# A change to a kernel

A Trainium2 kernel in raw Bass. Each change is traced through the code before it is run; then its result is given, and at the end why.

## The inputs

From the reference program:

~~~python
D_MODEL = 1024
BATCH = 1
SEQ = 256
DEPTH = 2
CTX_LEN = 256
GRID_W = 64
HG_HEADS = 4
HG_DK = 128
HG_DV = 128
HG_WIDTH = HG_HEADS * HG_DK
POOL_WINDOWS = (2, 4, 8, 16)
POOL_GROUPS = len(POOL_WINDOWS)
POOL_WIDTH = 512
POOL_GD = POOL_WIDTH // POOL_GROUPS
D_FF = 2816
CHUNK = 64
N_MOD = 9
EPS = 1e-6
IN_SIZES = (HG_WIDTH, HG_WIDTH, HG_WIDTH, HG_HEADS * HG_DV, HG_HEADS * HG_DV, POOL_WIDTH, D_MODEL, D_MODEL)
IN_COLS = sum(IN_SIZES)
IN_SPLITS = tuple(int(s) for s in np.cumsum(IN_SIZES)[:-1])
kernel_name = 'hgrn2_pool_macaron_hybrid'
_drawn_inputs = setup_inputs
def setup_inputs(seed: int = 0) -> dict:
    key = jax.random.key(seed)
    ks = jax.random.split(key, 19)
    nrm = lambda k, shape, s: jax.random.normal(k, shape, jnp.float32) * s
    return {
        'x': nrm(ks[0], (BATCH, SEQ, D_MODEL), 1.0),
        'c': nrm(ks[1], (BATCH, D_MODEL), 1.0),
        'ctx': nrm(ks[2], (BATCH, CTX_LEN, D_MODEL), 1.0),
        'c_ctx': nrm(ks[3], (D_MODEL,), 1.0),
        'ada_w': nrm(ks[4], (DEPTH, D_MODEL, N_MOD * D_MODEL), D_MODEL ** -0.5),
        'ada_b': nrm(ks[5], (DEPTH, N_MOD * D_MODEL), 0.02),
        'norm_w': 1.0 + nrm(ks[6], (DEPTH, 3, D_MODEL), 0.02),
        'ffn_wg': nrm(ks[7], (DEPTH, 2, D_MODEL, D_FF), D_MODEL ** -0.5),
        'ffn_wu': nrm(ks[8], (DEPTH, 2, D_MODEL, D_FF), D_MODEL ** -0.5),
        'ffn_wd': nrm(ks[9], (DEPTH, 2, D_FF, D_MODEL), D_FF ** -0.5),
        'w_in': nrm(ks[10], (DEPTH, D_MODEL, IN_COLS), D_MODEL ** -0.5),
        'lower_bounds': nrm(ks[11], (2, DEPTH, HG_WIDTH), 0.5),
        'hg_norm_w': 1.0 + nrm(ks[12], (DEPTH, HG_HEADS * HG_DV), 0.02),
        'pool_w': nrm(ks[13], (DEPTH, POOL_GROUPS, POOL_GD, POOL_GD), POOL_GD ** -0.5),
        'pool_scale': 1.0 + nrm(ks[14], (DEPTH, POOL_WIDTH), 0.02),
        'w_branch_a': nrm(ks[15], (DEPTH, HG_HEADS * HG_DV, D_MODEL), (HG_HEADS * HG_DV) ** -0.5),
        'w_branch_b': nrm(ks[16], (DEPTH, POOL_WIDTH, D_MODEL), POOL_WIDTH ** -0.5),
        'w_out': nrm(ks[17], (DEPTH, D_MODEL, D_MODEL), D_MODEL ** -0.5),
        'final_norm_w': 1.0 + nrm(ks[18], (D_MODEL,), 0.02),
    }
def setup_inputs(seed=0):
    import zlib
    import numpy as np
    out = dict(_drawn_inputs(seed))
    spreads = {}
    factors = {'ctx': 5.795,
     'c_ctx': 4.887,
     'norm_w': 2.801,
     'lower_bounds': 8.0,
     'hg_norm_w': 8.0,
     'pool_scale': 6.244,
     'final_norm_w': 2.903}
    for name, (base, spread) in spreads.items():
        noise = np.random.default_rng([zlib.crc32(name.encode()), seed]).standard_normal(out[name].shape)
        drawn = base * np.exp(spread * noise) if base else spread * noise
        out[name] = __import__('jax').numpy.asarray(drawn.astype(out[name].dtype))
    for name, factor in factors.items():
        out[name] = (out[name] * factor).astype(out[name].dtype)
    return out
~~~

## The kernel

This version passes the check below. Parts that the changes do not touch are left out, as marked.

~~~python
from contextlib import ExitStack
import numpy as np
import concourse.bass as bass
import concourse.mybir as mybir
from concourse.alu_op_type import AluOpType as ALU
ACT = mybir.ActivationFunctionType
F32 = mybir.dt.float32
F32R = mybir.dt.float32r
BF16 = mybir.dt.bfloat16
U8 = mybir.dt.uint8
P = 128
D = 1024
ND = D // P
TOK = 256
ALL = 2 * TOK
NLAYER = 2
NMOD = 9
NF = 2816 // P
PARTS = (8, 8, 6)
NH = 4
# ... lines 21 to 23 left out
EPS = 1e-6
UNIT = 1024
RING = 4
AHEAD = 3
START = 2 * ND
# ... lines 29 to 36 left out
ROW_BANK = (6, 7, 3, 4)
LAST_NORM = 3 * NLAYER - 1
FFN_UNITS = 2 * NF + len(PARTS) * ND
MIX_UNITS = 4 + 4 + 3 * 6 + 6 + 2 * ND + ND
LAYER_UNITS = 2 * FFN_UNITS + MIX_UNITS
LAST_UNITS = 2 * NF + NF
N_UNITS = START + NLAYER * LAYER_UNITS - FFN_UNITS + LAST_UNITS
# ... lines 44 to 64 left out
def program(nc, resid_in, c_in, c_cols_in, cols_in, poolw_in, box_in, masks_in, ident_in, fin_in, weights, adaw, gate_dram, out):
    with ExitStack() as stack:
        sem = lambda name: stack.enter_context(nc.semaphore(name))
# ... lines 68 to 90 left out
        S, T, A, AX, scan_at = [], [], [], [], []
# ... lines 92 to 116 left out
        h_tok, _ = sb("h_tok", [P, 2, D], F32, v_at)
        gate_rows, _ = sb("gate_rows", [P, D], F32, sig_a_at)
        fin_rows, _ = sb("fin_rows", [P, D], F32, sig_a_at + 4096)
        out_tok, _ = sb("out_tok", [P, 2, D], F32, sig_a_at + 8192)
        gated, _ = sb("gated", [P, 2, 512], F32, scan_at[1])
        head_t, _ = sb("head_t", [P, 2, ALL])
        r_cols, _ = sb("r_cols", [P, 2, ALL // P])
# ... lines 124 to 129 left out
        lb_e, _ = sb("lb_e", [P, 4, NLAYER * 2 * NH])
# ... lines 131 to 133 left out
        ident, _ = sb("ident", [P, P])
        ones, _ = sb("ones", [P, P])
        eps_c, _ = sb("eps_c", [P, 1])
# ... lines 137 to 139 left out
        bank = [stack.enter_context(nc.psum_tensor(f"bank{i}", [P, 512], F32)) for i in range(8)]
# ... lines 141 to 144 left out
        s_used = sem("units_multiplied")
# ... lines 146 to 167 left out
        s_diag = sem("diag_ready")
        s_bc = sem("rstd_spread")
# ... lines 170 to 197 left out
        s_phi = sem("p_hi_ready")
        s_plo = sem("p_lo_ready")
        s_sgb = sem("sig_b_out")
        s_mt = sem("merge_a")
        s_mg = sem("branches_merged")
# ... lines 203 to 208 stand in the diff
        s_fh = sem("final_residual")
        s_fsq = sem("final_squares")
        s_fb = sem("final_bias")
        s_fstd = sem("final_std")
        s_frec = sem("final_rstd")
        s_fw = sem("final_weighted")
        s_fin_a = sem("out_rows_scalar")
        s_fin_v = sem("out_rows_vector")
# ... lines 217 to 220 left out
        def streams(ntok):
            return range(ntok // TOK)
        def span(s):
            return slice(s * TOK, (s + 1) * TOK)
        block = stack.enter_context(nc.Block())
        @block.sync
        def _(sp):
# ... lines 228 to 235 left out
            with sp.Fori(START // RING + 1, N_UNITS // RING) as i:
                for j in range(RING):
                    sp.wait_ge(s_used, i * RING + (j - RING + 1))
                    sp.dma_start(raw[:, j, :], weights[bass.ds(i * RING + j, 1)].rearrange("a p n -> (a p) n")
                                 ).then_inc(s_raw[j], 16)
            i = N_UNITS // RING
            for j in range(N_UNITS % RING):
                sp.wait_ge(s_used, i * RING + (j - RING + 1))
                sp.dma_start(raw[:, j, :], weights[i * RING + j]).then_inc(s_raw[j], 16)
            for t in range(2):
                sp.wait_ge(s_fin_v, t + 1)
                sp.dma_start(out[:, t, 512:D], out_tok[:, t, 512:D]).then_inc(s_out, 16)
            sp.wait_ge(s_out, 16 * 4)
        @block.gpsimd
        def _(pool):
            pool.memset(ones[:], 1.0).then_inc(s_const, 1)
            pool.memset(eps_c[:], EPS).then_inc(s_const, 1)
# ... lines 253 to 257 left out
            def load(first, count):
                with pool.Fori(first // 2, (first + count) // 2) as i:
# ... lines 260 to 265 left out
                for s in range(2):
                    pool.dma_start(box[s][:], box_in[s]).then_inc(s_box, 16)
                pool.dma_start(poolw[:], poolw_in[layer]).then_inc(s_box, 16)
            ahead = ADA[(0, "mix")][0] + 6
            load(2, ahead - 2)
# ... lines 271 to 289 stand in the diff
                if unit_wait is not None:
                    pe.wait_ge(s_lo, unit_wait - START)
                for k in range(k0, k1):
                    if chunk_wait is not None:
                        pe.wait_ge(chunk_wait[0], chunk_wait[1] + k + 1)
                    first = k == k0 if start is None else start and k == k0
                    last = k == k1 - 1 if stop is None else stop and k == k1 - 1
                    pe.matmul(ps, w_hi[:, slot, k, :], hi(k), start=first, stop=False)
                    pe.matmul(ps, w_hi[:, slot, k, :], lo(k), start=False, stop=False)
                    mm = pe.matmul(ps, w_lo[:, slot, k, :], hi(k), start=False, stop=last)
                if done:
                    mm.then_inc(s_used, 1)
            def totals(ps, squares, nt):
                for t in range(nt // P):
                    mm = pe.matmul(ps[:, t:t + 1], squares[:, t * P:(t + 1) * P], ones[:, 0:1],
                                   start=True, stop=True)
                return mm
            def start_columns():
                pe.wait_ge(s_load, 32)
                for b in range(START):
                    if b % 4 == 0:
                        pe.wait_ge(s_rows, b // 4 + 1)
                    mm = pe.matmul(bank[0][:, 2 * b:2 * b + 2], start_rows[0:2, b // 4, b % 4 * P:(b % 4 + 1) * P],
                                   ident[0:2, 0:2], start=True, stop=True)
                mm.then_inc(s_cols, 1)
            def keep_busy(n, count):
                if n in (0, LAST_NORM):
# ... lines 317 to 331 stand in the diff
                for s in range(nstream):
                    for t in range(2):
# ... lines 334 to 340 stand in the diff
                        mm = pe.matmul(bank[4 + 2 * s][:, t:t + 1], sq[:, 1, s * TOK + t * P:s * TOK + (t + 1) * P],
                                       ones[:, 0:1], start=False, stop=True, skip_group_check=True)
                    mm.then_inc(s_ssq, 1)
# ... lines 344 to 356 stand in the diff
                at = u_count(n_norm)
                side_by_side = 5 if nt == ALL else 4
                if nt == ALL:
                    pe.wait_ge(s_ufirst, n_norm + 1)
# ... lines 361 to 381 left out
                for g in range(AHEAD):
                    for k in range(side_by_side, ND):
# ... lines 384 to 388 left out
                        mm = pe.matmul(bank[g][:, 0:nt], w_hi[:, g, k, :], u_lo[:, k, 0:nt], start=False,
                                       stop=(k == ND - 1), skip_group_check=True)
                    mm.then_inc(s_used, 1)
            def down_rows(part, n, base, hid):
                if part == 0:
                    pe.wait_ge(s_htok, 4)
                last_part = part == len(PARTS) - 1
                for u in range(n):
                    half_of, j = u // (n // 2), u % (n // 2)
# ... lines 398 to 401 left out
                    for kk, t in cells:
                        f = 2 * j + kk
                        if half_of == 0 and t == 0:
                            pe.wait_ge(s_hid_lo, hid + f + 1)
                        ps = bank[4 + 2 * half_of + t]
                        ts = slice(t * P, (t + 1) * P)
                        wh = view(w_hi, u % RING * UNIT + kk * 512, [1, 512])
                        wl = view(w_lo, u % RING * UNIT + kk * 512, [1, 512])
                        pe.matmul(ps[:], hid_hi[:, f, ts], wh, start=(part == 0 and f == 0), stop=False,
                                  skip_group_check=True)
                        pe.matmul(ps[:], hid_hi[:, f, ts], wl, start=False, stop=False, skip_group_check=True)
                        mm = pe.matmul(ps[:], hid_lo[:, f, ts], wh, start=False, stop=(last_part and f == n - 1),
                                       skip_group_check=True)
                        if last_part and u == n - 1 and t == 0 and kk == 1:
                            mm.then_inc(s_down, 1)
                    mm.then_inc(s_used, 1)
            def ffn(layer, which, n_norm):
# ... lines 419 to 423 left out
                hid, res = hid_count(layer, which), res_count(layer, which)
                def up(i, b):
                    pe.wait_ge(s_up_free, i * 2 + (hid + b + 1))
                    for j in (2 * b, 2 * b + 1):
                        half(bank[j][:, 0:ntok], j, 0, ND, hi, lo, i * 4 + (base + j + 1), done=True)
                for part, n in enumerate(PARTS):
                    if part == 0:
# ... lines 431 to 437 stand in the diff
                        up(i, 1)
                    base += 2 * n
                    if n_norm == LAST_NORM:
                        down_rows(part, n, base, hid)
                        base += n
                        hid += n
                        continue
                    with pe.Fori(0, ND // 4) as i:
                        for j in range(4):
                            pe.wait_ge(s_res, i * 4 + (res + j + 1))
                            half(bank[4 + j][:, 0:ntok], j % RING, 0, n, hh, hl, i * 4 + (base + j + 1),
                                 (s_hid_lo, hid) if j == 0 else None, done=True)
                    base += ND
                    hid += n
                    res += ND
            def scan_step(layer, head, step):
# ... lines 454 to 459 left out
                tiles = range(2 * (ffn_tok(layer, 1) // TOK))
                if step == STEP_STATE:
                    for a in range(2):
                        k0 = TOK + a * P
                        pe.matmul(ps[:, a * TOK:(a + 1) * TOK], Sh[:, 0, k0:k0 + P], Sh[:, 2, 0:TOK],
                                  start=True, stop=False)
                        mm = pe.matmul(ps[:, a * TOK:(a + 1) * TOK], Sh[:, 3, k0:k0 + P], Sh[:, 1, 0:TOK],
                                       start=False, stop=True)
                elif step == STEP_CROSS:
                    for t in tiles:
                        here, there = t * P, (t ^ 1) * P
                        key, query = (0, 2) if t % 2 == 0 else (3, 1)
                        mm = pe.matmul(ps[:, here:here + P], Sh[:, key, here:here + P],
                                       Sh[:, query, there:there + P], start=True, stop=True)
                else:
                    for t in tiles:
                        if step == 0:
                            mm = pe.matmul(ps[:, t * P:(t + 1) * P], Sh[:, 2, t * P:(t + 1) * P],
# ... lines 478 to 480 left out
                        mm = pe.matmul(ps[:, here], mixed[:, step % 2, 0, here], mixed[:, step % 2, 1, here],
                                       start=True, stop=True)
                mm.then_inc(s_score, 1)
            def head_out(layer, head):
# ... lines 485 to 493 left out
                for a in range(2):
                    mm = pe.matmul(o[:, 0:TOK], vh(2 + a), AX[par][:, a, :], start=False, stop=(a == 1))
                if ffn_tok(layer, 1) == ALL:
                    for a in range(2):
                        mm = pe.matmul(o[:, TOK:ALL], vh(2 + a), A[par][:, 1, a * TOK:(a + 1) * TOK],
                                       start=(a == 0), stop=(a == 1))
                mm.then_inc(s_av, 1)
            def head_total(layer, head):
                n = layer * NH + head
                pe.wait_ge(s_hsq, n + 1)
                totals(bank[6], head_t[:, 0, :], ffn_tok(layer, 1)).then_inc(s_hss, 1)
            def head_spread(layer, head):
# ... lines 506 to 508 left out
                pe.matmul(bank[6][:, 0:nt], ones[:], head_t[:, 0, 0:nt], start=True, stop=True).then_inc(s_hbc, 1)
            def natural(banks, unit, j, ntile, half_of=(0, 2), u_wait=None, n_norm=None, bank_wait=None):
# ... lines 511 to 513 left out
                for kk in range(*half_of):
# ... lines 515 to 531 left out
                    for t in range(ntile):
                        ts = slice(t * P, (t + 1) * P)
                        mm = pe.matmul(bank[banks[t]][:], u_lo[:, k, ts], wh, start=False, stop=(k == ND - 1))
                if half_of[1] == 2:
                    mm.then_inc(s_used, 1)
            def mixer(layer, n_norm):
# ... lines 538 to 602 left out
                for g in range(NG):
                    for s in streams(nt):
                        for a in range(2):
                            mm = pe.matmul(bank[g][:, span(s)], pv[:, 2 * s + a, g * P:(g + 1) * P],
                                           box[s][:, a, g, :], start=(a == 0), stop=(a == 1))
                    mm.then_inc(s_dmm, 1)
# ... lines 609 to 645 left out
            for u in range(START):
# ... lines 647 to 649 left out
                for q in range(2):
                    mm = pe.matmul(bank[2 * m + q][0:2, :], c_cols[:, k, :],
                                   start_w[k // 4][:, u % ND, q * 512:(q + 1) * 512],
                                   start=(k == 0), stop=(k == ND - 1))
                mm.then_inc(s_used, 1)
# ... lines 655 to 662 left out
        def _(act):
            tables = [0]
            def split_next(base, i, j):
                act.wait_ge(s_used, i * 4 + (base + j - RING + 1) if i is not None else base + j - RING + 1)
                landed = (base + j - START) // RING + 1
                act.wait_ge(s_raw[j % RING], ((i + landed) if i is not None else landed) * 16)
                act.activation(view(w_hi, (j % RING) * UNIT, [1, UNIT]), raw[:, j % RING, :], ACT.Copy
# ... lines 670 to 684 left out
                        act.wait_ge(s_rlast, n)
                    else:
                        act.wait_ge(s_res, 4 + res + d + 1)
                    act.activation(sq[:, 1, span(s)], h[:, d, span(s)], ACT.Square).then_inc(s_sq, 1)
            def load_sqrt():
# ... lines 690 to 701 stand in the diff
                for d in range(ND):
                    for s in streams(nt):
                        act.wait_ge(s_nt, 2 * ND * n + 2 * d + (s + 1) * 2 * TOK // nt)
                        ins = act.activation(u_hi[:, d, span(s)], norm_t[:, d % 4, span(s)], ACT.Identity,
                                             bias=shift_c[:, s, d:d + 1])
                        if d == 0 and s == 0 and nt == ALL:
# ... lines 708 to 718 stand in the diff
                if n_norm == 0:
                    act.wait_ge(s_cland, 16)
                    act.activation(silu_c[:], silu_c[:], ACT.Silu).then_inc(s_silu_c, 1)
                base = ffn_base(layer, which)
# ... lines 723 to 742 stand in the diff
                    res = res_count(layer, which) + part * ND
                    if to_norm:
                        load_sqrt()
                        for d in range(ND):
                            split_next(base + d // 4 * 4, None, d % 4 + AHEAD)
                            square(n_norm + 1, d, res)
                    else:
                        with act.Fori(0, rounds) as i:
# ... lines 751 to 753 left out
            def proj(layer, head, which, ps, nt):
# ... lines 755 to 761 left out
                else:
                    act.activation(T[par][:, which - 1, :], ps[:], ACT.Sigmoid).then_inc(s_proj, 1)
                    act.activation(S[par][:, 0 if which == 1 else 3, :], ps[:], ACT.Sigmoid, scale=-1.0
                                   ).then_inc(s_proj, 1)
            def mix_directions(n, step, nt):
# ... lines 767 to 769 left out
                for m, (array, other) in enumerate(((0, 3), (1, 2))):
                    ins = act.activation(view(mixed, (step % 2 * 2 + m) * ALL, [2 * hb, nt // (2 * hb)], [hb, 2], [1, hb]),
                                         view(S[n % 2], array * ALL, [2 * hb, nt // (2 * hb)],
                                              [(other - array) * ALL + hb, 2], [1, hb]), ACT.Copy)
                ins.then_inc(s_mix, 1)
            def head_std(n, nt):
                act.wait_ge(s_hss, n + 1)
                act.activation(r_cols[:, 1, 0:nt // P], bank[6][:, 0:nt // P], ACT.Sqrt, bias=eps_c[:],
                               scale=1.0 / P).then_inc(s_hstd, 1)
            def head_hi(layer, head, nt):
                act.wait_ge(s_at, layer * NH + head + 1)
                act.activation(a_hi[:, head, 0:nt], head_t[:, 1, 0:nt], ACT.Copy).then_inc(s_ahi, 1)
            def mixer(layer, n_norm):
# ... lines 783 to 785 left out
                for j in range(4):
                    if j == 3:
                        split_next(base, None, j + AHEAD)
                        act.wait_ge(s_used, base + 4)
# ... lines 790 to 795 left out
                for j in range(4):
                    split_next(base, None, j + AHEAD)
                    act.wait_ge(s_used, base + j + 1)
                    proj(layer, 0, j, bank[4 + j], nt if j in (0, 3) else ALL)
                base += 4
                for head in range(NH):
                    n = layer * NH + head
                    par = head % 2
                    for piece in range(12):
# ... lines 805 to 809 left out
                        if piece % 2:
                            act.wait_ge(s_used, base + j + 1)
# ... lines 812 to 831 left out
                        elif piece == NSTEP:
# ... lines 833 to 835 left out
                            act.activation(head_t[:, 0, 0:nt], bank[7][:, 0:nt], ACT.Square).then_inc(s_hsq, 1)
# ... lines 837 to 842 left out
                def gate_b(ps, b, unit_used):
                    act.wait_ge(s_used, unit_used)
# ... lines 845 to 848 left out
                for g in range(NG):
                    act.wait_ge(s_dmm, layer * NG + g + 1)
                    act.activation(dpool[:, g, 0:nt], bank[g][:, 0:nt], ACT.Copy).then_inc(s_dout, 1)
# ... lines 852 to 869 left out
                with act.Fori(0, ND // 2 - 1) as i:
# ... lines 871 to 877 left out
                load_sqrt()
                for d in range(ND):
                    split_next(base + d // 4 * 4, None, d % 4 + AHEAD)
                    square(n_norm + 1, d, res_count(layer, 0) + len(PARTS) * ND)
            act.dma_start(cols[:], cols_in).then_inc(s_load, 16)
            act.dma_start(ident[:], ident_in).then_inc(s_load, 16)
# ... lines 884 to 886 left out
            act.activation(lb_e[:, 1, :], lb_e[:, 0, :], ACT.Exp).then_inc(s_silu_c, 1)
# ... lines 888 to 897 left out
            def scaled_rows(t):
                act.wait_ge(s_fw, t + 1)
                act.wait_ge(s_frec, t + 1)
                act.activation(out_tok[:, t, 0:512], out_tok[:, t, 0:512], ACT.Copy, scale=r_cols[:, 1, 2 + t:3 + t]
# ... lines 902 to 919 stand in the diff
        def _(dve):
            chain = [0]
            def link(ins):
                chain[0] += 1
                ins.then_inc(s_chain, 1)
                dve.wait_ge(s_chain, chain[0])
            def split_lo(base, i, j):
                dve.wait_ge(s_hi, i * 4 + (base + j + 1 - START) if i is not None else base + j + 1 - START)
                dve.tensor_tensor(view(w_lo, (j % RING) * UNIT, [1, UNIT]), raw[:, j % RING, :],
                                  view(w_hi, (j % RING) * UNIT, [1, UNIT]).bitcast(F32), ALU.subtract
                                  ).then_inc(s_lo, 1)
            def ada_pair(pair, first, cells=range(2)):
                for j in cells:
                    dve.wait_ge(s_aland[j], (pair + first // 2 + 1) * 16)
                    for s in range(2):
                        dve.wait_ge(s_ada, pair * 4 + (2 * (first + j) + s + 1))
                        dve.scalar_tensor_tensor(
                            out=junk[:, s, :], in0=ada_raw[:, j, :], scalar=1.0, in1=silu_c[:, s, :],
                            op0=ALU.mult, op1=ALU.mult,
                            accum_out=mod[:, s, bass.ds(pair * 2 + (START + first + j), 1)]).then_inc(s_ada, 1)
# ... lines 940 to 944 left out
            def norm_columns(layer, k0, norm_i):
                if layer or k0:
                    dve.wait_ge(s_ada, 2 + 2 * ((layer * NMOD + k0 + 2) * ND - START))
                link(dve.tensor_tensor(scale_c[:], mod_of(layer, k0 + 1), column(cols, k0 + 1, layer), ALU.add))
                link(dve.scalar_tensor_tensor(out=scale_c[:], in0=scale_c[:], scalar=1.0,
                                              in1=view(cols, C_NORM + (layer * 3 + norm_i) * ND, [0, 2], [1, ND]),
                                              op0=ALU.add, op1=ALU.mult))
                link(dve.tensor_tensor(shift_c[:], mod_of(layer, k0), column(cols, k0, layer), ALU.add))
            def gate_columns(layer, k, factor):
                dve.wait_ge(s_ada, 2 + 2 * ((layer * NMOD + k + 1) * ND - START))
                link(dve.tensor_tensor(gate_c[:], mod_of(layer, k), column(cols, k, layer), ALU.add))
                link(dve.tensor_scalar(gate_c[:], gate_c[:], factor, None, ALU.mult))
            def spread(std, into, offset, nt):
# ... lines 958 to 962 left out
            def add_squares(n, d):
# ... lines 964 to 969 left out
                dve.tensor_tensor(sq_sum[:, 0:nt], sq_sum[:, 0:nt], sq[:, d % 2, 0:nt], ALU.add).then_inc(s_sqs, 1)
            def norm(n):
                nt = norm_tok(n)
                for s in streams(nt):
                    dve.wait_ge(s_std, stream_count(n) + s + 1)
                    spread(r_cols[:, 0, 2 * s:2 * s + 2], diag, s * TOK, TOK).then_inc(s_diag, 1)
                if n == 0:
                    dve.wait_ge(s_cols, 1)
                    link(dve.tensor_copy(mod[:, :, 0:START], view(bank[0], 0, [1, 2], [2, START])))
                    norm_columns(0, 0, 0)
                    for j in range(AHEAD):
                        split_lo(START, None, j)
                def scaled(d):
                    for s in streams(nt):
                        if d == 0:
                            dve.wait_ge(s_bc, stream_count(n) + s + 1)
                        dve.scalar_tensor_tensor(out=norm_t[:, d % 4, span(s)], in0=h[:, d, span(s)],
                                                       scalar=scale_c[:, s, d:d + 1], in1=bank[5 + 2 * s][:, 0:TOK],
                                                       op0=ALU.mult, op1=ALU.mult).then_inc(s_nt, 2 * TOK // nt)
                def low(d):
                    dve.wait_ge(s_uhi, u_count(n) + d + 1)
                    for s in streams(nt):
                        ins = dve.scalar_tensor_tensor(out=u_lo[:, d, span(s)], in0=norm_t[:, d % 4, span(s)],
                                                       scalar=shift_c[:, s, d:d + 1],
                                                       in1=u_hi[:, d, span(s)].bitcast(F32),
                                                       op0=ALU.add, op1=ALU.subtract)
# ... lines 996 to 1001 left out
            def residual(d, ps, nt, last=False):
                for s in streams(nt):
                    hd = h[:, bass.ds(d, 1), span(s)].rearrange("p a n -> p (a n)")
                    ins = dve.scalar_tensor_tensor(
                        out=hd, in0=ps[:, span(s)],
                        scalar=gate_c[:, s, bass.ds(d, 1)], in1=hd, op0=ALU.mult, op1=ALU.add)
# ... lines 1008 to 1013 stand in the diff
                norm(n_norm)
                if n_norm == 0:
                    dve.wait_ge(s_silu_c, 3)
                    dve.wait_ge(s_mland, 16)
                    link(dve.tensor_copy(masks[:], masks_f[:]))
                base = ffn_base(layer, which)
                hid = hid_count(layer, which)
                last_ffn = layer == NLAYER - 1 and which == 1
                ada_at = ADA.get((layer, f"ffn{which}"), (None, 0))[0]
                for part, n in enumerate(PARTS):
                    with dve.Fori(0, n // 2) as i:
                        for b in range(2):
                            split_lo(base, i, 2 * b + AHEAD)
                            dve.wait_ge(s_silu, i * 2 + (hid + b + 1))
                            dve.tensor_tensor(hid_t[:, b, 0:nt], silu_t[:, b, 0:nt], bank[2 * b + 1][:, 0:nt],
                                              ALU.mult).then_inc(s_up_free, 1)
                            dve.wait_ge(s_hid_hi, i * 2 + (hid + b + 1))
# ... lines 1031 to 1035 left out
                            split_lo(base, i, 2 * b + AHEAD + 1)
                        if ada_at is not None:
                            ada_pair(i, ada_at)
                    base += 2 * n
                    hid += n
                    if ada_at is not None:
# ... lines 1042 to 1049 stand in the diff
                                split_lo(base, i, j + AHEAD)
                        base += n
                        continue
                    if part == 0:
                        gate_columns(layer, k0 + 2, 0.5)
                    rounds = ND // 4
                    to_norm = part == len(PARTS) - 1
                    if to_norm:
# ... lines 1058 to 1061 left out
                        for d in range(ND):
                            dve.wait_ge(s_used, base + d + 1)
                            residual(d, bank[4 + d % 4], nt, d == ND - 1)
                            split_lo(base + d // 4 * 4, None, d % 4 + AHEAD)
                            add_squares(n_norm + 1, d)
                    else:
                        with dve.Fori(0, rounds) as i:
                            for j in range(4):
                                dve.wait_ge(s_used, i * 4 + (base + j + 1))
                                residual(i * 4 + j, bank[4 + j], nt)
                                split_lo(base, i, j + AHEAD)
# ... lines 1073 to 1077 left out
            def prepare_head(layer, head):
# ... lines 1079 to 1083 left out
                for d in range(2):
                    dve.tensor_scalar(T[par][:, d, :], T[par][:, d, :], one_of(d), lb_of(d), ALU.mult, ALU.add)
# ... lines 1086 to 1091 left out
            def prepare_step(n, step):
                Sh, Th = S[n % 2], T[n % 2]
                nt = ffn_tok(n // NH, 1)
                if step == 1:
                    link(dve.tensor_tensor(Sh[:, 2, 0:nt], Sh[:, 1, 0:nt], Th[:, 0, 0:nt], ALU.mult))
                    dve.tensor_tensor(Sh[:, 1, 0:nt], Sh[:, 1, 0:nt], Th[:, 1, 0:nt], ALU.mult).then_inc(s_prep, 1)
# ... lines 1098 to 1121 left out
            def head_diag(n, nt):
                dve.wait_ge(s_hstd, n + 1)
                spread(r_cols[:, 1, 0:nt // P], head_t, 0, nt).then_inc(s_hdg, 1)
# ... lines 1125 to 1132 left out
            def merge(layer, head, step):
# ... lines 1134 to 1137 left out
                if step == 0:
                    dve.tensor_tensor(dst, src, view(ident, 0, [0, ns], [0, 2], [1, P]), ALU.mult).then_inc(s_merge, 1)
# ... lines 1140 to 1142 left out
            def mixer(layer, n_norm):
# ... lines 1144 to 1198 left out
                dve.wait_ge(s_used, base)
# ... lines 1200 to 1220 left out
                def merge_branches(i, b, at):
                    dve.wait_ge(s_used, i * 4 + (base + at + 1))
# ... lines 1223 to 1225 left out
                    dve.tensor_tensor(mix_t[:, b, 1, 0:nt], sig_b[:, b, 0:nt], bank[4 * b + 2][:, 0:nt],
                                      ALU.mult).then_inc(s_mt, 1)
                    dve.wait_ge(s_mt, i * 2 + (layer * ND + b + 1))
                    dve.tensor_tensor(sa, mix_t[:, b, 0, 0:nt], mix_t[:, b, 1, 0:nt], ALU.add).then_inc(s_mg, 1)
# ... lines 1230 to 1252 left out
                if layer == NLAYER - 1:
                    dve.wait_ge(s_ada, 2 + 2 * ((layer * NMOD + NMOD) * ND - START))
                    at0 = (layer * NMOD + NMOD - 1) * ND
                    link(dve.tensor_tensor(lb_e[:, 0, 0:ND], mod[:, 0, at0:at0 + ND],
                                           cols[:, C_ADAB + at0:C_ADAB + at0 + ND], ALU.add))
                    dve.tensor_scalar(lb_e[:, 0, 0:ND], lb_e[:, 0, 0:ND], 0.5, None, ALU.mult).then_inc(s_gf, 1)
                for d in range(ND):
                    dve.wait_ge(s_used, base + d + 1)
                    residual(d, bank[OUT_BANK[d % 4]], nt, d == ND - 1)
                    split_lo(base + d // 4 * 4, None, d % 4 + AHEAD)
# ... lines 1263 to 1271 left out
            cell = lambda t, l: view(lb_e, t * NLAYER * 2 * NH + l * NH, [NLAYER * NH, 2], [1, NH])
            one = lambda t: view(lb_e, t * NLAYER * 2 * NH, [NH, 2], [1, NH])
            link(dve.tensor_tensor(one(2), low(0), low(1), ALU.max))
            for l in range(NLAYER):
                link(dve.tensor_tensor(cell(0, l), low(l), one(2), ALU.subtract))
            dve.wait_ge(s_silu_c, 2)
            link(dve.tensor_tensor(one(3), cell(1, 0), cell(1, 1), ALU.add))
            link(dve.reciprocal(one(3), one(3)))
            for l in range(NLAYER):
                link(dve.tensor_tensor(cell(0, l), cell(1, l), one(3), ALU.mult))
            link(dve.tensor_tensor(lb[:, :, 0, :], cell(0, 0), cell(0, 0), ALU.subtract))
            link(dve.tensor_tensor(lb[:, :, 1, :], cell(0, 0), cell(0, 1), ALU.add))
            link(dve.tensor_tensor(lb[:, :, 1, :], lb[:, :, 1, :], cell(0, 0), ALU.subtract))
            link(dve.tensor_scalar(one_lb[:], lb[:], -1.0, 1.0, ALU.mult, ALU.add))
            for d in range(ND):
                add_squares(0, d)
            for b in range(4):
                dve.wait_ge(s_used, START - 1 + b // 2)
                dve.tensor_copy(start_rows[0:2, b, :], bank[b][0:2, :]).then_inc(s_rows, 1)
            n_norm = 0
            for layer in range(NLAYER):
                ffn(layer, 0, n_norm)
# ... lines 1294 to 1328 stand in the diff
    return (2 * layer + which) * NF
def res_count(layer, which):
    return layer * (2 * len(PARTS) + 1) * ND + which * (len(PARTS) + 1) * ND
def norm_res(n):
    return res_count(n // 3, 0) + (0, len(PARTS) * ND, (len(PARTS) + 1) * ND)[n % 3]
# ... lines 1334 to 1337 left out
def norm_tok(n):
    return ALL if n < 3 * NLAYER - 1 else TOK
def u_count(n):
    return ND * (n + n // 3 + (n % 3 == 2))
def kernel(x, c, ctx, c_ctx, ada_w, ada_b, norm_w, ffn_wg, ffn_wu, ffn_wd, w_in, lower_bounds,
# ... lines 1343 to 1354 left out
    def ffn_units(l, n):
        units, f0 = [], 0
        gate, up = columns(wg[l, n]), columns(wu[l, n])
        for size in PARTS:
# ... lines 1359 to 1423 left out
    args.append(nc.dram_tensor("gate_dram", (ND, P), F32).ap())
# ... lines 1425 to 1428 left out
~~~

## The check

Each version is built for the chip and then run in the instruction-level simulator with its race detector on. The run must end, and the outputs must be finite and agree with the reference within bounds. A version can fail by a data race, a semaphore race, a deadlock, NaN or inf, wrong values, a read of memory that it has not written, or a refusal by the build. The simulator fills memory that was never written with NaN and refuses most reads of bytes that still belong to an earlier tile. The race detector takes semaphore waits and drains, with what follows from them, as order. Queue order serves between TensorE's matmuls and transposes, except in the row-tile case below; on another engine it does not order a compute instruction's write after an earlier compute instruction's read, whatever the distance. It also counts as data races, when nothing orders them, two engines on one PSUM bank and 32-partition quadrant, reads included; two matmuls from different row tiles of one tiling mode into one bank and quadrant; and two Pool instructions in which different Q7 cores both read or both write the same 16 partitions, the cores being counted from each operand's start partition. A wait on an engine's compute instruction covers its earlier compute instructions. Most reads of SBUF or PSUM bytes last written under another tensor's name are refused, padding included.

## Change 1, to the kernel above

~~~diff
--- before.py
+++ after.py
@@ -203,6 +203,7 @@
         s_tr = sem("residual_transposed")
         s_htok = sem("residual_rows_out")
         s_gf = sem("last_gate_ready")
+        s_grow = sem("last_gate_row_out")
         s_gd = sem("last_gate_stored")
         s_frows = sem("last_rows_landed")
         s_down = sem("first_tile_done")
@@ -271,19 +272,13 @@
             mixer_tables(0)
             load(ahead, N_ADA - ahead)
             mixer_tables(1)
-            pool.wait_ge(s_gf, 1)
-            pool.dma_start(gate_dram.rearrange("d p -> p d"), lb_e[:, 0, 0:ND], allow_slow_non_contiguous=True).then_inc(s_gd, 16)
+            pool.wait_ge(s_grow, 1)
+            pool.dma_start(gate_dram[:, :], head_t[0:ND, 0, 0:P]).then_inc(s_gd, 16)
             pool.wait_ge(s_gd, 16)
             pool.wait_ge(s_used, ffn_base(NLAYER - 1, 1))
             pool.dma_start(gate_rows[:], gate_dram.rearrange("d p -> (d p)").partition_broadcast(P)
                            ).then_inc(s_frows, 16)
             pool.dma_start(fin_rows[:], fin_in.partition_broadcast(P)).then_inc(s_frows, 16)
-            pool.wait_ge(s_frows, 32)
-            for n in range(3):
-                pool.wait_ge(s_fh, n + 1)
-                at_n = slice(512 * (n // 2), 512 * (n // 2) + 512)
-                pool.tensor_tensor(out_tok[:, n % 2, at_n], h_tok[:, n % 2, at_n], fin_rows[:, at_n], ALU.mult
-                                   ).then_inc(s_fw, 1)
         @block.tensor
         def _(pe):
             def half(ps, slot, k0, k1, hi, lo, unit_wait, chunk_wait=None, done=False, start=None, stop=None):
@@ -317,15 +312,20 @@
                     return
                 for _ in range(count):
                     pe.matmul(bank[3][:, 0:P], ones[:], ident[:], start=True, stop=True)
-            def residual_rows(n, group):
+            def residual_rows(n, first, last):
                 if n != LAST_NORM:
                     return
-                for b in group:
-                    t, half_of = ROW_BANK.index(b) % 2, ROW_BANK.index(b) // 2
-                    for d in range(4):
-                        mm = pe.matmul(bank[b][:, d * P:(d + 1) * P], h[:, 4 * half_of + d, t * P:(t + 1) * P], ident[:],
-                                       start=True, stop=True)
-                    mm.then_inc(s_tr, 1)
+                if first == 0:
+                    pe.wait_ge(s_gf, 1)
+                    pe.matmul(bank[5][0:ND, TOK:TOK + P], lb_e[:, 0, 0:ND], ident[:], start=True, stop=True
+                              ).then_inc(s_tr, 1)
+                for m in range(first, last):
+                    b, d = ROW_BANK[m // 4], m % 4
+                    t, half_of = m // 4 % 2, m // 8
+                    mm = pe.matmul(bank[b][:, d * P:(d + 1) * P], h[:, 4 * half_of + d, t * P:(t + 1) * P], ident[:],
+                                   start=True, stop=True)
+                    if d == 3:
+                        mm.then_inc(s_tr, 1)
             def norm_total(n):
                 nstream = norm_tok(n) // TOK
                 pe.wait_ge(s_sqs, (ND - 2) * (n + 1))
@@ -334,7 +334,7 @@
                         pe.matmul(bank[4 + 2 * s][:, t:t + 1], sq_sum[:, s * TOK + t * P:s * TOK + (t + 1) * P],
                                   ones[:, 0:1], start=(t == 0), stop=False, skip_group_check=True)
                 keep_busy(n, KEEP_BUSY[0])
-                residual_rows(n, (6,))
+                residual_rows(n, 0, 5)
                 for s in range(nstream):
                     pe.wait_ge(s_sq, sq_count(n) + ND + s)
                     for t in range(2):
@@ -344,13 +344,13 @@
                 if n == 0:
                     start_columns()
                 keep_busy(n, KEEP_BUSY[1])
-                residual_rows(n, (7,))
+                residual_rows(n, 5, 9)
                 for s in range(nstream):
                     pe.wait_ge(s_diag, stream_count(n) + s + 1)
                     pe.matmul(bank[5 + 2 * s][:, 0:TOK], ones[:], view(diag, s * TOK, [1, TOK]), start=True, stop=True
                               ).then_inc(s_bc, 1)
                 keep_busy(n, KEEP_BUSY[2])
-                residual_rows(n, (3, 4))
+                residual_rows(n, 9, 16)
             def abreast(nt, unit, n_norm):
                 for g in range(AHEAD):
                     pe.wait_ge(s_lo, unit - START + g)
@@ -431,7 +431,7 @@
                         pe.wait_ge(s_up_free, hid + 2)
                         abreast(ntok, base + 1, n_norm)
                         if n_norm == LAST_NORM:
-                            pe.wait_ge(s_htok, 1)
+                            pe.wait_ge(s_htok, 3)
                         half(bank[3][:, 0:ntok], 3, 0, ND, hi, lo, base + 4, done=True)
                     with pe.Fori(int(part == 0), n // 2) as i:
                         up(i, 0)
@@ -690,12 +690,21 @@
                 tables[0] += 1
                 act.activation(sqrt_junk[:], eps_c[:], ACT.Sqrt).then_inc(s_table, 1)
                 act.wait_ge(s_table, tables[0])
+            def rows_out(n):
+                act.wait_ge(s_tr, n + 2)
+                act.activation(h_tok[:, n % 2, 512 * (n // 2):512 * (n // 2) + 512], bank[ROW_BANK[n]][:], ACT.Copy
+                               ).then_inc(s_htok, 1)
             def norm(n):
                 nt = norm_tok(n)
                 for s in streams(nt):
                     act.wait_ge(s_ssq, stream_count(n) + s + 1)
                     act.activation(r_cols[:, 0, 2 * s:2 * s + 2], bank[4 + 2 * s][:, 0:2], ACT.Sqrt, bias=eps_c[:],
                                    scale=1.0 / D).then_inc(s_std, 1)
+                if n == LAST_NORM:
+                    act.wait_ge(s_tr, 1)
+                    act.activation(head_t[0:ND, 0, 0:P], bank[5][0:ND, TOK:TOK + P], ACT.Copy).then_inc(s_grow, 1)
+                    rows_out(0)
+                    rows_out(1)
                 if n == 0:
                     for j in range(AHEAD):
                         split_next(START, None, j)
@@ -708,11 +717,7 @@
                             ins.then_inc(s_ufirst, 1)
                     ins.then_inc(s_uhi, 1)
                 if n == LAST_NORM:
-                    for b in (3, 6, 7, 4):
-                        t, half_of = ROW_BANK.index(b) % 2, ROW_BANK.index(b) // 2
-                        act.wait_ge(s_tr, ROW_BANK.index(b) + 1)
-                        act.activation(h_tok[:, t, 512 * half_of:512 * half_of + 512], bank[b][:], ACT.Copy
-                                       ).then_inc(s_htok, 1)
+                    rows_out(2)
             def ffn(layer, which, n_norm):
                 nt = ffn_tok(layer, which)
                 norm(n_norm)
@@ -723,20 +728,28 @@
                 hid = hid_count(layer, which)
                 last_ffn = layer == NLAYER - 1 and which == 1
                 for part, n in enumerate(PARTS):
-                    with act.Fori(0, n // 2) as i:
+                    def pair(i, base=base, hid=hid):
                         for b in range(2):
                             split_next(base, i, 2 * b + AHEAD)
+                            if last_ffn and part == 0 and b == 0 and isinstance(i, int):
+                                rows_out(3)
                             act.wait_ge(s_used, i * 4 + (base + 2 * b + 2))
                             act.activation(silu_t[:, b, 0:nt], bank[2 * b][:, 0:nt], ACT.Silu).then_inc(s_silu, 1)
                             act.wait_ge(s_up_free, i * 2 + (hid + b + 3))
                             act.activation(hid_hi[:, bass.ds(i * 2 + b, 1), 0:nt].rearrange("p a n -> p (a n)"),
                                            hid_t[:, b, 0:nt], ACT.Copy).then_inc(s_hid_hi, 1)
                             split_next(base, i, 2 * b + AHEAD + 1)
+                    peeled = int(last_ffn and part == 0)
+                    if peeled:
+                        pair(0)
+                    with act.Fori(peeled, n // 2) as i:
+                        pair(i)
                     base += 2 * n
                     hid += n
                     rounds = ND // 4
                     to_norm = part == len(PARTS) - 1
                     if last_ffn and to_norm:
+                        load_sqrt()
                         for j in range(n - AHEAD):
                             split_next(base, None, j + AHEAD)
                         return
@@ -902,18 +915,20 @@
                                ).then_inc(s_fin_a, 1)
                 act.wait_ge(s_fin_a, t + 1)
                 act.dma_start(out[:, t, 0:512], out_tok[:, t, 0:512]).then_inc(s_out, 16)
-            load_sqrt()
             for n in range(4):
                 t, half_of = n % 2, n // 2
                 act.wait_ge(s_fh, n + 1)
                 act.activation(junk[:, t, 512 * half_of:512 * half_of + 512],
                                h_tok[:, t, 512 * half_of:512 * half_of + 512], ACT.Square,
                                accum_out=r_cols[:, 0, n:n + 1]).then_inc(s_fsq, 1)
+                act.wait_ge(s_fsq, n + 1)
                 if half_of:
-                    act.wait_ge(s_fsq, n + 1)
                     act.wait_ge(s_fb, t + 1)
                     act.activation(r_cols[:, 1, 2 + t:3 + t], r_cols[:, 0, n:n + 1], ACT.Sqrt,
                                    bias=r_cols[:, 1, t:t + 1], scale=1.0 / D).then_inc(s_fstd, 1)
+                else:
+                    act.activation(r_cols[:, 1, t:t + 1], r_cols[:, 0, n:n + 1], ACT.Identity, bias=eps_c[:],
+                                   scale=1.0 / D).then_inc(s_fb, 1)
             for t in range(2):
                 scaled_rows(t)
         @block.vector
@@ -1008,6 +1023,11 @@
                     if last and s == 0 and nt == ALL:
                         ins.then_inc(s_rlast, 1)
                 ins.then_inc(s_res, 1)
+            def final_residual(n):
+                t, half_of = n % 2, n // 2
+                at_n = slice(512 * half_of, 512 * half_of + 512)
+                link(dve.tensor_tensor(gated[:, t, :], bank[4 + n][:], gate_rows[:, at_n], ALU.mult))
+                dve.tensor_tensor(h_tok[:, t, at_n], h_tok[:, t, at_n], gated[:, t, :], ALU.add).then_inc(s_fh, 1)
             def ffn(layer, which, n_norm):
                 nt = ffn_tok(layer, which)
                 k0 = 6 * which
@@ -1042,8 +1062,14 @@
                         ada_at += n
                     if last_ffn:
                         if part == len(PARTS) - 1:
-                            for j in range(n - AHEAD):
-                                split_lo(base, None, j + AHEAD)
+                            split_lo(base, None, AHEAD)
+                            split_lo(base, None, AHEAD + 1)
+                            dve.wait_ge(s_htok, 4)
+                            dve.wait_ge(s_frows, 32)
+                            dve.wait_ge(s_used, base + n // 2)
+                            final_residual(0)
+                            split_lo(base, None, AHEAD + 2)
+                            final_residual(1)
                             return
                         with dve.Fori(0, n // 4) as i:
                             for j in range(4):
@@ -1294,35 +1320,24 @@
                 mixer(layer, n_norm + 1)
                 ffn(layer, 1, n_norm + 2)
                 n_norm += 3
-            def final_residual(n):
-                t, half_of = n % 2, n // 2
-                at_n = slice(512 * half_of, 512 * half_of + 512)
-                link(dve.tensor_tensor(gated[:, t, :], bank[4 + n][:], gate_rows[:, at_n], ALU.mult))
-                dve.tensor_tensor(h_tok[:, t, at_n], h_tok[:, t, at_n], gated[:, t, :], ALU.add).then_inc(s_fh, 1)
-            def reciprocal_and_scale(t):
+            def final_out(t):
                 std = r_cols[:, 1, 2 + t:3 + t]
                 dve.wait_ge(s_fstd, t + 1)
                 dve.reciprocal(std, std).then_inc(s_frec, 1)
                 dve.wait_ge(s_frec, t + 1)
-                dve.wait_ge(s_fw, 3)
-                dve.tensor_scalar(out_tok[:, t, 512:D], out_tok[:, t, 512:D], std, None, ALU.mult).then_inc(s_fin_v, 1)
-            dve.wait_ge(s_htok, 4)
-            dve.wait_ge(s_frows, 32)
-            dve.wait_ge(s_used, N_UNITS - PARTS[-1] // 2)
-            for n in range(2):
-                final_residual(n)
+                dve.scalar_tensor_tensor(out=out_tok[:, t, 512:D], in0=h_tok[:, t, 512:D], scalar=std,
+                                         in1=fin_rows[:, 512:D], op0=ALU.mult, op1=ALU.mult).then_inc(s_fin_v, 1)
+            dve.wait_ge(s_fh, 2)
             for t in range(2):
-                dve.wait_ge(s_fsq, t + 1)
-                dve.tensor_scalar(r_cols[:, 1, t:t + 1], r_cols[:, 0, t:t + 1], 1.0 / D, EPS, ALU.mult, ALU.add
-                                  ).then_inc(s_fb, 1)
+                dve.tensor_tensor(out_tok[:, t, 0:512], h_tok[:, t, 0:512], fin_rows[:, 0:512], ALU.mult
+                                  ).then_inc(s_fw, 1)
             dve.wait_ge(s_down, 1)
             final_residual(2)
             dve.wait_ge(s_used, N_UNITS)
             final_residual(3)
             dve.wait_ge(s_fh, 4)
-            link(dve.tensor_tensor(out_tok[:, 1, 512:D], h_tok[:, 1, 512:D], fin_rows[:, 512:D], ALU.mult))
             for t in range(2):
-                reciprocal_and_scale(t)
+                final_out(t)
 def ffn_tok(layer, which):
     return TOK if layer == NLAYER - 1 and which == 1 else ALL
 def hid_count(layer, which):
~~~

### Trace

1. The hunks, in order.
- New semaphore `s_grow`.
- Pool: the gate store reads `head_t[0:ND, 0, 0:P]` after `s_grow`; three `out_tok` products go, with waits on `s_frows` and `s_fh`.
- PE `residual_rows(n, first, last)`: a new matmul into `bank[5][0:ND, TOK:TOK + P]` with an extra `s_tr` increment; the 16 row matmuls are indexed by m.
- `norm_total`: ranges (0,5), (5,9), (9,16).
- PE `ffn`: the wait before bank 3 becomes `s_htok >= 3`.
- ACT: `rows_out`, a copy from bank 5 to `head_t`, rows 0 and 1 early, row 2 at the end of the norm.
- ACT `ffn`: the first pair is peeled and holds `rows_out(3)`; `load_sqrt()` moves into the last part.
- ACT tail: `s_fsq` waited on every n; ACT now produces `s_fb`.
- DVE: `final_residual(0)` and `(1)` move into the last part; `final_out` is fused; DVE produces `s_fw`.

2. `s_tr` counts. LAST_NORM = 5, `norm_tok(5)` = TOK, one stream. The gate matmul gives 1; m = 3, 7, 11, 15 give 2, 3, 4, 5 for banks 6, 7, 3, 4. `rows_out(n)` waits n + 2 and reads `ROW_BANK[n]`, which matches. With m = 9: b = 3, t = 0, half_of = 1, d = 1, and `rows_out(2)` writes `h_tok[:, 0, 512:1024]`. That agrees with the old mapping. The split banks hold only `start=True, stop=True` matmuls on disjoint columns. The Trainium skill, PSUM page, states that a first matmul clears bits and leaves data, so the earlier columns survive. The open group in bank 4 (`norm_total`) is not disturbed by (0,5), which touches banks 5, 6 and 7.

3. Can the early rows deadlock? `rows_out(1)` needs m = 7, which PE issues before `pe.wait_ge(s_diag, ...)`; `s_ssq` is already raised by then. `s_gf` is raised by DVE in the last mixer, ahead of the residuals that feed `s_sqs`. No cycle forms here.

4. Bank 5, previous users against the gate matmul. The matmul follows the `s_sqs` wait, which follows DVE's residuals of the mixer for d = 0 to 6. `lb_e[:, 0, 0:ND]` is written by DVE and covered by `s_gf`. The operands are fp32 [128, 8] and `ident` [128, 128], and the output is [8, 128] at partition 0, inside one bank. The output is fully written before ACT reads it under `s_tr >= 1`.

5. Bank 5, the ACT copy against later users. ACT order for n = 5:
`act.wait_ge(s_ssq, ...)`, Sqrt `.then_inc(s_std, 1)`, `act.wait_ge(s_tr, 1)`, then
`act.activation(head_t[0:ND, 0, 0:P], bank[5][0:ND, TOK:TOK + P], ACT.Copy).then_inc(s_grow, 1)`.
PE, with s = 0: `pe.wait_ge(s_diag, ...)`, then `pe.matmul(bank[5 + 2 * s][:, 0:TOK], ones[:], ...)`. This writes bank 5, all four quadrants, columns 0 to 255.
Is the ACT read (bank 5, quadrant 0, columns 256 to 383) ordered against that write?
- The chain into the matmul is Sqrt, `s_std`, DVE `spread`, `s_diag`, PE. It starts at the Sqrt, which comes before the copy on ACT. A wait on an engine's compute instruction covers its earlier compute instructions, not its later ones, so it does not cover the copy.
- `s_grow` is waited on only by Pool.
- PE's other waits before the matmul are `s_sqs`, `s_gf` and `s_sq`, all met by instructions older than the copy. The first PE wait on ACT work after the copy is in `abreast`, after the matmul.
- In the other direction, the copy waits only on `s_tr >= 1`, raised before the matmul.
Neither access is ordered after the other. The columns are disjoint, but the check counts two engines on one bank and quadrant, and the Trainium skill, PSUM page, states that a different address in the same bank and quadrant still collides. The body of `spread` is left out; its call passes no semaphore and it also serves `head_diag`, so no printed line closes the gap. This is a data race in the detector's sense on every schedule.

6. DVE on bank 5. `scaled(d)` reads `bank[5][:, 0:TOK]` after `s_bc`, which derives from the same chain. `scaled(0)` is likewise unordered with the ACT copy, a second engine pair on quadrant 0, met just after the first.

7. `head_t` and the Pool store. ACT writes partitions 0 to 7, columns 0 to 127 under the name `head_t`, and the DMA reads those bytes after `s_grow`. `gate_dram` is (8, 128) and row d receives `lb_e[p, 0, d]`, the same layout as before. The earlier PE reader `head_spread` precedes the gate matmul on PE, so `s_tr >= 1` covers it. The reload waits on `s_gd >= 16`.

8. Banks 3, 4, 6, 7 afterwards. `s_htok` rises in ACT order for banks 6, 7, 3, 4. PE waits 3 before writing bank 3, which is `rows_out(2)`, issued at the end of the norm after `s_uhi`. `down_rows` waits 4 before banks 4 to 7. ACT's Sqrt read of bank 4 precedes the chain to `s_diag`, and m = 12 to 15 come after that wait. `rows_out(3)` needs `s_tr >= 5`, already issued. One side effect: in the peeled pair `split_next` gets i = 0, not None, and computes the same values. These close.

9. Last part on DVE. n = 6; units u = 0 to 2 write banks 4 and 5 (half_of 0), u = 3 to 5 banks 6 and 7. `s_used >= base + 3` covers the first three. `split_lo` for AHEAD + 2 (unit base + 5, slot 1) waits on `s_hi`, whose ACT producer waited `s_used >= base + 2`. It is issued after `final_residual(0)`, which needs only units 0 to 2, split earlier. No cycle. `base + 3` equals the old `N_UNITS - 3`, since the last part has six units.

10. The tail. `dve.wait_ge(s_fh, 2)` orders the `h_tok[:, t, 0:512]` reads after their writes. `s_fw` reaches t + 1 for row t, which `scaled_rows` waits on. ACT raises `s_fb` at n = 0, 1 after `s_fsq`, and waits on it at n = 2, 3. `gated[:, 0]` is rewritten by `final_residual(2)` after the `s_fh >= 2` wait. `final_out` has `s_fh >= 4` and `s_frec`; it computes h times rstd times fin, as before. `fin_rows` is covered by DVE's `s_frows >= 32`. The three SBUF inputs start at partition 0. ACT writes to `r_cols[:, 1, 0:2]` come after `s_fh`, which follows DVE's earlier `head_diag` reads. No fault shows here.

11. Weighing. Counts, values and liveness hold on the printed lines. The ACT copy out of bank 5, quadrant 0, is unordered with PE's spreading matmul into that bank and with DVE's following reads. It is met in the last norm, before any tail code, and does not depend on timing. The forecast is a PSUM bank data race.

Verdict before the run: it fails with a data race (chance of passing: 5 in 100).

### Result

The version failed with a data race.

~~~text
PsumBankConflict: PSUM bank conflict (core 0): PE WRITE(bank5) and the earlier Activation READ(bank5) both use PSUM bank 5, partitions 0-31, and nothing orders them: the earlier instruction is Activation instruction #885 and engine PE is only synchronized with Activation instructions through #884.
Prior Instruction I-9008 : ACT Activation wait:S[residual_transposed]>=1 out=[dt.float32@head_t_95_set:[[1024, 8], [1, 128]]] in=[dt.float32@bank5_set+256:[[512, 8], [1, 128]], 0, 1, 0] func=ActivationFunctionType.Copy  update:S[last_gate_row_out]++1
Current Instruction I-6035 :  PE Matmult wait:S[diag_ready]>=11 out=[dt.float32@bank5_set:[[512, 128], [1, 256]]] in=[dt.float32@diag_83_set:[[512, 128], [1, 256]], dt.float32@ones_108_set:[[128, 128], [1, 128]]] start_tensor_calc=True stop_tensor_calc=True tile_size=(128, 128) tile_position=(0, 0)  update:S[rstd_spread]++1
~~~

## Trying a fix

Step 5 of the trace found this. Activation #885 is its copy from `bank5_set+256` into `head_t`, and the PE Matmult under `diag_ready` >= 11 is the spreading matmul; PE's knowledge ends at #884, the Sqrt. The repair makes PE wait on `s_grow` first, which also orders step 6's DVE reads.

~~~diff
--- before.py
+++ after.py
@@ -346,4 +346,6 @@
                 keep_busy(n, KEEP_BUSY[1])
                 residual_rows(n, 5, 9)
+                if n == LAST_NORM:
+                    pe.wait_ge(s_grow, 1)
                 for s in range(nstream):
                     pe.wait_ge(s_diag, stream_count(n) + s + 1)
~~~

The wait on `s_grow` puts the ACT copy before PE's write to bank 5, and DVE's reads follow that write through `s_bc`. ACT needs only `s_ssq` and `s_tr` >= 1 before the copy, both raised earlier by PE, so no cycle forms. The semaphore counts stay as they were. The risk is a second fault in the later row copies, the peeled pair or the moved residuals; steps 8 to 10 found none, so a pass is likely. Chance of passing: 86 in 100.

The patched version passed the check.

The run confirms that the wait on `s_grow` closes the reported pair, and the check reported no second fault; the patched version was not run on a chip. It cures the fault and keeps every part of the change: the spreading matmul now comes after the gate copy, while DVE's work up to `s_diag` may still run beside that copy. Moving the copy ahead of the Sqrt on ScalarE would let `s_std` cover it, untried here. The hunks were not tested alone.

## Why change 1 failed

The rule stands in the check and in the Trainium skill, PSUM page: two engines may not use one bank and 32-partition quadrant unordered, even on disjoint columns. The spreading matmul also stands in the kernel before the change, where the printed norm held no ScalarE read of bank 5 and so the chain through `s_std` had no copy to cover.

A chip would be harmed if the two overlap in time: that page reports `PSUM_COLLISION` and wrong read data. This was not run on a chip.

The trace in hindsight. No step needs correcting for this result. Step 5 decided it: it followed `s_diag` back to the Sqrt and saw that the copy comes later on ScalarE. It could not see the body of `spread`; the message settles that no wait there covers the copy. Its remark on the first later PE wait, in `abreast`, rested on left-out lines, as did step 4 on the mixer's earlier users of bank 5. The second pair of step 6, `scaled(0)` against the copy, was not reported, since the message names the first pair met; in the patched version `s_bc` orders it, because the spreading matmul now waits for the copy. That pass bears out steps 7 to 10 in the simulator only.

To carry over. When a change borrows free columns of a PSUM bank for a new matmul and its copy out, compare both with the accesses of other engines to that bank and quadrant: each such pair must be ordered, one way or the other. For an access that is to come after the copy, the wait chain into it has to start at the copy or later, since a chain from an earlier instruction of the copying engine does not cover the copy.
